# A change to a kernel

A Trainium2 kernel in raw Bass. Each change is traced through the code before it is run; then its result is given, and at the end why.

## The inputs

From the reference program:

~~~python
D_MODEL = 1024
BATCH = 1
SEQ = 256
DEPTH = 1
DEC_BATCH = 1
DEC_SEQ = 64
PAST_LEN = 512
CHUNK = 64
HEAD_DIM = 64
MIX_DIM = D_MODEL
ATT_DIM = MIX_DIM // 2
N_HEADS = ATT_DIM // HEAD_DIM
N_KV_HEADS = max(1, N_HEADS // 4)
Q_PER_KV = N_HEADS // N_KV_HEADS
KV_DIM = N_KV_HEADS * HEAD_DIM
CONV_DIM = MIX_DIM - ATT_DIM
CONV_W = 3
WINDOW = 128
WIN_CHUNKS = WINDOW // CHUNK
IN_DIM = ATT_DIM + 2 * KV_DIM + 3 * CONV_DIM
SPLITS = (ATT_DIM, ATT_DIM + KV_DIM, ATT_DIM + 2 * KV_DIM,
          ATT_DIM + 2 * KV_DIM + CONV_DIM, ATT_DIM + 2 * KV_DIM + 2 * CONV_DIM)
N_EXPERTS = 32
TOP_K = 4
D_FF = D_MODEL
SWIGLU_LIMIT = 7.0
SWIGLU_ALPHA = 1.702
ROW_BLOCK = 128
EPS = 1e-6
NEG = -1e30
kernel_name = 'hybrid_swa_sink_shortconv_moe_stream_step'
_drawn_inputs = setup_inputs
def setup_inputs(seed: int = 0) -> dict:
    key = jax.random.key(seed)
    ks = jax.random.split(key, 19)
    win_cache = min(WINDOW, PAST_LEN)
    def nrm(k, shape, scale=1.0):
        return jax.random.normal(k, shape, jnp.float32) * scale
    return {
        'x_prompt': nrm(ks[0], (BATCH, SEQ, D_MODEL)),
        'x_sample': nrm(ks[1], (DEC_BATCH, DEC_SEQ, D_MODEL)),
        'cache_k': nrm(ks[2], (DEPTH, DEC_BATCH, win_cache, N_KV_HEADS, HEAD_DIM)),
        'cache_v': nrm(ks[3], (DEPTH, DEC_BATCH, win_cache, N_KV_HEADS, HEAD_DIM)),
        'state_conv': nrm(ks[4], (DEPTH, DEC_BATCH, CONV_W - 1, CONV_DIM)),
        'norm1_g': 1.0 + nrm(ks[5], (DEPTH, D_MODEL), 0.1),
        'w_in': nrm(ks[6], (DEPTH, D_MODEL, IN_DIM), D_MODEL ** -0.5),
        'q_norm_g': 1.0 + nrm(ks[7], (DEPTH, HEAD_DIM), 0.1),
        'k_norm_g': 1.0 + nrm(ks[8], (DEPTH, HEAD_DIM), 0.1),
        'sinks': nrm(ks[9], (DEPTH, N_HEADS), 1.0),
        'conv_w': nrm(ks[10], (DEPTH, CONV_W, CONV_DIM), CONV_W ** -0.5),
        'w_out': nrm(ks[11], (DEPTH, MIX_DIM, D_MODEL), MIX_DIM ** -0.5),
        'norm2_g': 1.0 + nrm(ks[12], (DEPTH, D_MODEL), 0.1),
        'w_router': nrm(ks[13], (DEPTH, D_MODEL, N_EXPERTS), D_MODEL ** -0.5),
        'b_router': nrm(ks[14], (DEPTH, N_EXPERTS), 0.01),
        'w_gu': nrm(ks[15], (DEPTH, N_EXPERTS, D_MODEL, 2 * D_FF), D_MODEL ** -0.5),
        'b_gu': nrm(ks[16], (DEPTH, N_EXPERTS, 2 * D_FF), 0.01),
        'w_down': nrm(ks[17], (DEPTH, N_EXPERTS, D_FF, D_MODEL), D_FF ** -0.5),
        'b_down': nrm(ks[18], (DEPTH, N_EXPERTS, D_MODEL), 0.01),
    }
def setup_inputs(seed=0):
    import zlib
    import numpy as np
    out = dict(_drawn_inputs(seed))
    spreads = {}
    factors = {'q_norm_g': 2.719, 'sinks': 8.0, 'b_gu': 8.0, 'b_down': 8.0}
    for name, (base, spread) in spreads.items():
        noise = np.random.default_rng([zlib.crc32(name.encode()), seed]).standard_normal(out[name].shape)
        drawn = base * np.exp(spread * noise) if base else spread * noise
        out[name] = __import__('jax').numpy.asarray(drawn.astype(out[name].dtype))
    for name, factor in factors.items():
        out[name] = (out[name] * factor).astype(out[name].dtype)
    return out
~~~

## The kernel

This version passes the check below. Parts that the changes do not touch are left out, as marked.

~~~python
from contextlib import ExitStack
import concourse.bass as bass
from concourse import mybir
ALU = mybir.AluOpType
ACT = mybir.ActivationFunctionType
AX = mybir.AxisListType
F32 = mybir.dt.float32
F32R = mybir.dt.float32r
I32 = mybir.dt.int32
P = 128
CHUNK = 64
HEAD_DIM = 64
TOP_K = 4
EPS = 1e-6
LIMIT = 7.0
ALPHA = 1.702
CAP = 64
NO_LOGIT = 3.0e38
def hybrid_layer_kernel(nc, x_prompt, x_sample, cache_k, cache_v, state_conv, norm1_g, w_in, q_norm_g,
# ... lines 20 to 22 left out
    SEQ, D = x_prompt.shape[1:]
    DEC = x_sample.shape[1]
# ... lines 25 to 27 left out
    KV = NKV * HEAD_DIM
    ATT = NH * HEAD_DIM
    CONV = conv_w.shape[2]
    CW = conv_w.shape[1]
    WIN = cache_k.shape[2]
    NE = w_router.shape[2]
    FF = w_down.shape[2]
    KT = D // P
    FT = FF // P
    CT = CONV // P
    TOK = SEQ + DEC
    NT = 3
    TT = [(0, P), (P, P), (2 * P, DEC)]
    HALF = D // 2
# ... lines 42 to 46 left out
    PAIRS = NE // 2
    ROUNDS = -(-TOK // CAP)
    FLAT = 2 * FF
    GUC, DNC = KT, FT * D // FLAT
    CH = GUC + DNC
    FPC = FLAT // D
    RING = 17
# ... lines 54 to 57 left out
    with ctx:
        def sb(name, shape, dt=F32):
            return ctx.enter_context(nc.sbuf_tensor(name, shape, dt))
        class Region:
# ... lines 62 to 66 left out
            def put(self, name, *shape, dt=F32, at=None, rows=P):
                size = 4
                for d in shape:
                    size *= d
                at = self.at if at is None else at
                assert at % 32 == 0 and at + size <= self.size, (self.name, name, at + size)
                self.at = at + -(-size // 32) * 32
                return nc.alloc_sbuf_tensor_at(name, [rows, *shape], dt, offset=self.base + at)
        def sem(name):
            return ctx.enter_context(nc.semaphore(name))
        ps = ctx.enter_context(nc.psum_tensor("ps", [P, 8, 512], F32))
# ... lines 78 to 83 left out
        ring = ring_region.put("ring", RING, FLAT)
# ... lines 85 to 89 left out
        BCH_SLOTS = ring_region.at // SLOT
        w_o = ring_region.put("w_o", MIX, D)
        mixT = ring_region.put("mixT", MIX, TOK)
        uT = ring_region.put("uT", CT, UW)
        bias_rows = ring_region.put("bias_rows", 2 * FF, rows=NE, at=15 * SLOT)
# ... lines 95 to 107 stand in the diff
        ohT_last = work_region.put("ohT_last", NT * P, dt=F32R, at=32768)
        v_nat = work_region.put("v_nat", NT, KV, at=0)
        k_out = work_region.put("k_out", 2, KV)
        ck_nat = work_region.put("ck_nat", KV)
        cv_nat = work_region.put("cv_nat", KV)
# ... lines 113 to 117 left out
        qT = work_region.put("qT", NCH, NH // NKV, CHUNK, at=20480)
        kT = work_region.put("kT", TOK)
        c_sb = work_region.put("c_sb", TOK)
        probsT = work_region.put("probsT", 2, 512, at=28672)
        qk_sq = work_region.put("qk_sq", 1 + QT, TOK, at=32768)
# ... lines 123 to 130 stand in the diff
        head_ones = sb("head_ones", [P, P])
        row_ids = sb("row_ids", [P, CAP])
        eps = sb("eps", [P, 1])
        vec = sb("vec", [P, NV])
        sink_row = sb("sink_row", [P, NH])
# ... lines 136 to 139 left out
        hn = sb("hn", [P, NT, D])
# ... lines 141 to 151 left out
        sel = sb("sel", [P, NT, NE])
        neg_top = sb("neg_top", [P, NT])
        gates = sb("gates", [P, NT, NE])
        gsum = sb("gsum", [P, NT])
        rank = sb("rank", [P, NT, NE])
# ... lines 157 to 164 stand in the diff
        b_down_in, sink_in, router_in = sem("b_down_in"), sem("sink_in"), sem("router_in")
        vec_in, bias_in, ck_in, cv_in = (sem(n) for n in ("vec_in", "bias_in", "ck_in", "cv_in"))
        chunk_in = [sem(f"chunk_in{q}") for q in range(RING)]
        chunk_used = sem("chunk_used")
        kv_stored = sem("kv_stored")
        y_stored = sem("y_stored")
        zeroed, consts, eps_set, heads_set = sem("zeroed"), sem("consts"), sem("eps_set"), sem("heads_set")
        router_set, conv_pad = sem("router_set"), sem("conv_pad")
        x_sumsq, x_std, x_rstd, x_scaled = (sem(n) for n in ("x_sumsq", "x_std", "x_rstd", "x_scaled"))
        vec_turned, vec_ready = sem("vec_turned"), sem("vec_ready")
        bias_turned, bias_ready = sem("bias_turned"), sem("bias_ready")
        x_turned, xnT_ready = sem("x_turned"), sem("xnT_ready")
        qk_done, qk_squared, head_ss, head_std, head_rstd, qk_ready = (sem(n) for n in (
            "qk_done", "qk_squared", "head_ss", "head_std", "head_rstd", "qk_ready"))
        v_done, v_ready = sem("v_done"), sem("v_ready")
        bch_done, c_copied, u_ready, cv_step, conv_mixed = (sem(n) for n in (
            "bch_done", "c_copied", "u_ready", "cv_step", "conv_mixed"))
        sink_set, scores_done, smx_step, smx_neg, exp_done, probs_ready = (sem(n) for n in (
            "sink_set", "scores_done", "smx_step", "smx_neg", "exp_done", "probs_ready"))
        probs_turned, probsT_ready, att_done, att_mixed = (sem(n) for n in (
            "probs_turned", "probsT_ready", "att_done", "att_mixed"))
        k_turned, k_out_ready, u_turned, u_out_ready = (sem(n) for n in (
            "k_turned", "k_out_ready", "u_turned", "u_out_ready"))
        out_done, h_ready, h_sumsq, h_std, h_rstd, hn_ready = (sem(n) for n in (
            "out_done", "h_ready", "h_sumsq", "h_std", "h_rstd", "hn_ready"))
        hn_turned, hnT_ready, logits_done = sem("hn_turned"), sem("hnT_ready"), sem("logits_done")
        route, top_ready, gexp_done, sel_ready, ranked, rank_ready = (sem(n) for n in (
# ... lines 192 to 204 stand in the diff
        scattered, last_but_one, added, y_ready = (sem(n) for n in ("scattered", "last_but_one", "added", "y_ready"))
        B_VEC = 5
        XT_BANK = [(0, 1), (2, 3), (4,)]
        QK_BANK = [3, 4, 5, 0, 1]
# ... lines 209 to 216 left out
        LG = ps[:, 3:3 + NT, 0:NE]
        RK = ps[:, 6, 0:2 * NE].rearrange("p (t e) -> p t e", t=2)
        RK_LAST = ps[:, 4, 0:2 * NE].rearrange("p (t e) -> p t e", t=2)
        def turned_h(t):
            n = TT[t][1]
# ... lines 222 to 236 stand in the diff
        for j in range(PAIRS + 1):
            if j < PAIRS:
                ORDER += [(2 * j + s, c) for c in range(GUC) for s in range(2)]
            if j > 0:
                ORDER += [(2 * j - 2 + s, c) for c in range(GUC, CH) for s in range(2)]
        NTH = {ec: n for n, ec in enumerate(ORDER)}
        ALL = len(ORDER)
        def used_up_to(e, c):
            return NTH[(e, c)] + 1
# ... lines 246 to 250 left out
        def key_window(c):
            if c == SAMPLE:
                return 0, WIN + DEC
            first = max(0, c - WIN // CHUNK)
            return (first % 2) * CHUNK, (c + 1 - first) * CHUNK
        def features(part, f):
            m, a = f // FPC, f % FPC
            first = part * FF + m * FPC * P + a
            return slice(first, first + FPC * (P - 1) + 1, FPC)
# ... lines 260 to 280 left out
        def _(sp):
            def load(e, c, slot, arrived):
                src = gu_dram[e, c] if c < GUC else dn_dram[e, c - GUC]
# ... lines 284 to 314 left out
            def again(n, e):
                sp.wait_ge(chunk_used, n * CH + ALL - CH)
# ... lines 317 to 321 left out
        def _(pool):
            pool.memset(ident[:, :], 0.0).then_inc(zeroed, 1)
            pool.memset(ones[:, :], 1.0).then_inc(zeroed, 1)
            pool.wait_ge(zeroed, 2)
            pool.affine_select(out=ident[:, :], in_=ident[:, :], compare_op=ALU.not_equal, fill=1.0,
                               base=0, pattern=[[-1, P]], channel_multiplier=1).then_inc(consts, 1)
            pool.affine_select(out=before[:, :], in_=ones[:, :], compare_op=ALU.is_gt, fill=0.0,
                               base=0, pattern=[[1, P]], channel_multiplier=-1).then_inc(consts, 1)
# ... lines 330 to 335 stand in the diff
            pool.dma_start(rows_of(new_k_sample)[0:roll, :], ck_nat[DEC:WIN, :]).then_inc(kv_stored, 16)
            pool.wait_ge(cv_in, 16)
            pool.dma_start(rows_of(new_v_sample)[0:roll, :], cv_nat[DEC:WIN, :]).then_inc(kv_stored, 16)
            pool.wait_ge(v_ready, 2)
            pool.dma_start(rows_of(new_v_prompt), v_nat[:, 1, :]).then_inc(kv_stored, 16)
            pool.dma_start(rows_of(new_v_sample)[roll:WIN, :], v_nat[0:DEC, 2, :]).then_inc(kv_stored, 16)
            pool.wait_ge(k_out_ready, 2)
            pool.dma_start(rows_of(new_k_prompt), k_out[:, 0, :]).then_inc(kv_stored, 16)
            pool.dma_start(rows_of(new_k_sample)[roll:WIN, :], k_out[0:DEC, 1, :]).then_inc(kv_stored, 16)
            pool.wait_ge(bch_done, 3 * CT)
            pool.dma_start(g2[:, :], norm2_g.to_broadcast([P, D])).then_inc(router_in, 16)
            pool.dma_start(b_rt[:, :], b_router.to_broadcast([P, NE])).then_inc(router_in, 16)
            pool.dma_start(w_rt[:, :, :], w_router.rearrange("l (k p) e -> p (l k) e", p=P)).then_inc(router_in, 16)
# ... lines 349 to 355 stand in the diff
            mm = nc.tensor.matmul
            pe.wait_ge(consts, 3)
            for t, (_, n) in enumerate(TT):
# ... lines 359 to 364 left out
                if t == 0:
                    pe.wait_ge(vec_in, 16 * 7)
                    nc.tensor.transpose(ps[:, B_VEC, 0:NV], vec_rows[:, :], ident[0:NV, 0:NV]).then_inc(vec_turned, 1)
                    pe.wait_ge(ck_in, 16)
                    nc.tensor.transpose(ps[:, B_VEC, P:2 * P], ck_nat[:, :], ident[:, :]).then_inc(vec_turned, 1)
# ... lines 370 to 387 left out
            for i in range(1 + QT):
                if i == 2:
                    pe.wait_ge(vec_ready, 2)
                for k in range(KT):
                    cols = w_qkv[:, k, ATT:ATT + KV] if i == 0 else w_qkv[:, k, (i - 1) * P:i * P]
# ... lines 393 to 462 left out
            for n in range(3 * CT):
                j, part = n // 3, n % 3
# ... lines 465 to 499 left out
            def project_out(t, halves=(0, 1), tiles=range(MIX)):
                t0, n = TT[t]
# ... lines 502 to 510 left out
            def logits(t):
# ... lines 512 to 524 left out
                for k in range(KT):
                    last = mm(LG[0:n, t, :], hnT[:, k, 0:n], w_rt[:, k, :], start=(k == 0), stop=(k == KT - 1))
                last.then_inc(logits_done, 1)
            def ranks(out, counted, t0, nt):
                mm(out[:, :, :], ones[:, :], sel_sum[:, t0:t0 + counted, :], start=True, stop=False,
# ... lines 530 to 547 stand in the diff
            project_out(2, (0,))
            logits(1)
            project_out(2, (1,), range(MIX // 2))
            pe.wait_ge(sel_ready, 2)
            ranks(RK, 2, 0, 2)
# ... lines 553 to 579 stand in the diff
            def down(j, m, hid=he, out=Y):
                first, second = NTH[(2 * j, GUC + m)], NTH[(2 * j + 1, GUC + m)]
                for n in (first, second):
                    pe.wait_ge(chunk_in[n % RING], arrivals(n))
                for a in range(FPC):
                    for half in range(2):
                        f = FPC * m + a
                        cols = slice(a * D + half * HALF, a * D + (half + 1) * HALF)
                        even = mm(out[0:CAP, half, :], hid[:, f, 0:CAP], ring[:, first % RING, cols],
                                  start=(f == 0), stop=(f == FT - 1))
                        odd = mm(out[CAP:P, half, :], hid[:, f, CAP:P], ring[:, second % RING, cols],
# ... lines 591 to 680 stand in the diff
                    t, half = u // 2, u % 2
                    last = mm(ps[:, LAST_BANK[u], :], to[:, t * P:(t + 1) * P], y[:, half * HALF:(half + 1) * HALF],
                              start=start, stop=stop, skip_group_check=True)
                    if stop:
                        last.then_inc(scattered, 1)
                return last
            pe.wait_ge(he_ready, PAIRS)
            pe.wait_ge(u_biased, PAIRS)
# ... lines 689 to 698 stand in the diff
                    scatter_last(y_lo, ohT, False, False).then_inc(last_but_one, 1)
            pe.wait_ge(yh_ready, PAIRS)
            scatter_last(y_hi, ohT_last, False, False)
            pe.wait_ge(yl_ready, PAIRS)
            scatter_last(y_lo, ohT_last, False, True)
# ... lines 704 to 721 stand in the diff
                    for a in range(FPC):
                        for half in range(2):
                            f = FPC * m + a
                            last = mm(Y[0:CAP, half, :], he[:, f, 0:CAP],
                                      ring[:, GUC + m, a * D + half * HALF:a * D + (half + 1) * HALF],
                                      start=(f == 0), stop=(f == FT - 1))
                    last.then_inc(chunk_used, 1)
                pe.wait_ge(ohT_ready, n + PAIRS)
                pe.wait_ge(yl_ready, n + PAIRS)
                for u in range(2 * NT):
                    t, half = u // 2, u % 2
# ... lines 733 to 739 stand in the diff
        @block.scalar
        def _(act):
            A = nc.scalar.activation
            rows = vec_rows
            act.dma_start(rows[V_G1:V_G1 + KT, :], norm1_g.rearrange("l (k p) -> (l k) p", p=P)).then_inc(vec_in, 16)
            act.dma_start(rows[V_CONV:V_CONV + CW * CT, :],
                           conv_w.rearrange("l w (c p) -> (l w c) p", p=P)).then_inc(vec_in, 16)
            for g in range(2):
                half = slice(g * HEAD_DIM, (g + 1) * HEAD_DIM)
                act.dma_start(rows[V_QG:V_QG + 1, half], q_norm_g).then_inc(vec_in, 16)
                act.dma_start(rows[V_KG:V_KG + 1, half], k_norm_g).then_inc(vec_in, 16)
# ... lines 751 to 782 left out
            def exps(c):
                off, n = key_window(c)
                act.wait_ge(smx_neg, 2 * (c + 1))
                for b in range(4):
                    A(probs[:, b, off:off + n], SC[:, b, off:off + n], ACT.Exp, bias=smx[:, 2, b:b + 1],
                      scale=HEAD_DIM ** -0.5, accum_out=smx[:, 4, b:b + 1]).then_inc(exp_done, 1)
# ... lines 789 to 826 left out
            def copy_hnT(t):
# ... lines 828 to 831 left out
                nc.scalar.copy(hnT[:, :, 0:n], turned_h(t)).then_inc(hnT_ready, 1)
# ... lines 833 to 835 left out
            copy_hnT(1)
            rms_h(2)
            copy_hnT(2)
# ... lines 839 to 899 stand in the diff
            V = nc.vector
            V.memset(eps[:, :], EPS).then_inc(eps_set, 1)
            dve.wait_ge(consts, 3)
# ... lines 903 to 930 left out
            for i in range(1 + QT):
# ... lines 932 to 938 left out
                for a in range(2):
                    head = 2 * (i - 1) + a
                    g, j = head // (NH // NKV), head % (NH // NKV)
                    src = slice(a * HEAD_DIM, (a + 1) * HEAD_DIM)
# ... lines 943 to 1014 left out
            def norm_h(t):
                _, n = TT[t]
                for half in range(2):
                    cols = slice(half * HALF, (half + 1) * HALF)
# ... lines 1019 to 1044 left out
            def rank_tiles(tiles, told):
                dve.wait_ge(ranked, told)
                src = RK[:, :, :] if told == 1 else RK_LAST[:, 0:1, :]
# ... lines 1048 to 1073 left out
            rank_tiles(slice(2, NT), 2).then_inc(oh_ready, 1)
            V.tensor_copy(counts[:, :], RK_LAST[:, 1, :]).then_inc(counts_ready, 1)
            then(V.tensor_reduce(most[:, :], RK_LAST[:, 1, :], AX.X, ALU.max))
            V.tensor_copy(most_i[:, :], most[:, :]).then_inc(counts_ready, 1)
            dve.wait_ge(counts_ready, 2)
            V.memset(smx[:, 0, 0:1], 0.0).then_inc(rank_ready, 1)
            def mark(e, experts=2):
                return V.tensor_tensor(
# ... lines 1082 to 1161 stand in the diff
                V.memset(smx[:, 0, 2:3], 0.0)
# ... lines 1163 to 1177 stand in the diff
        'sinks', 'conv_w', 'w_out', 'norm2_g', 'w_router', 'b_router', 'w_gu', 'b_gu', 'w_down', 'b_down']
_OUTS = [(1, 256, 1024), (1, 64, 1024), (1, 1, 128, 2, 64), (1, 1, 128, 2, 64), (1, 1, 2, 512),
         (1, 1, 128, 2, 64), (1, 1, 128, 2, 64), (1, 1, 2, 512)]
# ... lines 1181 to 1191 left out
    for i, shape in enumerate(_OUTS):
# ... lines 1193 to 1197 left out
~~~

## The check

Each version is built for the chip and then run in the instruction-level simulator with its race detector on. The run must end, and the outputs must be finite and agree with the reference within bounds. A version can fail by a data race, a semaphore race, a deadlock, NaN or inf, wrong values, a read of memory that it has not written, or a refusal by the build. The simulator fills memory that was never written with NaN and refuses most reads of bytes that still belong to an earlier tile.

## Change 1, to the kernel above

~~~diff
--- before.py
+++ after.py
@@ -95,13 +95,14 @@
         work_region = Region("work_region", 39936)
         xT = [work_region.put(f"xT{b}", KT, 2 * CAP) for b in range(2)]
         gu_sb = work_region.put("gu_sb", FLAT)
-        sg = work_region.put("sg", FT, 2 * CAP)
+        b_dn = work_region.put("b_dn", D, rows=NE)
         he = work_region.put("he", FT, 2 * CAP)
         y_hi = work_region.put("y_hi", D, dt=F32R)
         y_lo = work_region.put("y_lo", D, dt=F32R)
-        xe = work_region.put("xe", D)
         oh = work_region.put("oh", NT, 2, CAP)
+        ohg = work_region.put("ohg", NT, 2, CAP)
         ohT = work_region.put("ohT", NT * P, dt=F32R)
+        gatesT = work_region.put("gatesT", NT * P, rows=NE)
         ge = work_region.put("ge", FT, 2 * CAP, at=8192)
         ue = work_region.put("ue", FT, 2 * CAP)
         he_last = work_region.put("he_last", FT, 2 * CAP, at=0)
@@ -123,8 +124,6 @@
         junk = work_region.put("junk", D, at=28672)
         hnT = work_region.put("hnT", KT, P, at=8192)
         g2 = work_region.put("g2", D)
-        gatesT = work_region.put("gatesT", NT * P, rows=NE)
-        b_dn = work_region.put("b_dn", D, rows=NE, at=24576)
         ident = sb("ident", [P, P])
         ones = sb("ones", [P, P])
         before = sb("before", [P, P])
@@ -157,8 +156,7 @@
         counts = sb("counts", [P, NE], I32)
         most = sb("most", [P, 1])
         most_i = sb("most_i", [P, 1], I32)
-        gate_col = sb("gate_col", [P, NT])
-        gate_row = sb("gate_row", [P, 2])
+        gate_row = sb("gate_row", [P, 1])
         x_in = [sem(f"x_in{t}") for t in range(2)]
         wqkv_in, wch_in, wb_in, wo_in = sem("wqkv_in"), sem("wch_in"), sem("wb_in"), sem("wo_in")
         first_marked = sem("first_marked")
@@ -192,13 +190,12 @@
             "route", "top_ready", "gexp_done", "sel_ready", "ranked", "rank_ready"))
         counts_ready = sem("counts_ready")
         rows_moved, round_set = sem("rows_moved"), sem("round_set")
-        gates_turned, gatesT_ready, b_spread, b_added = (sem(n) for n in (
-            "gates_turned", "gatesT_ready", "b_spread", "b_added"))
-        oh_ready, oh_again, oh_turned, ohT_ready = (sem(n) for n in (
-            "oh_ready", "oh_again", "oh_turned", "ohT_ready"))
-        xe_done, xe_copied, xe_turned, xT_ready = (sem(n) for n in (
-            "xe_done", "xe_copied", "xe_turned", "xT_ready"))
-        gu_copied, gu_turned = sem("gu_copied"), sem("gu_turned")
+        gates_turned, gatesT_ready = sem("gates_turned"), sem("gatesT_ready")
+        oh_ready, ohg_step, ohg_ready, oh_turned, gate_ready, ohT_ready = (sem(n) for n in (
+            "oh_ready", "ohg_step", "ohg_ready", "oh_turned", "gate_ready", "ohT_ready"))
+        gathered, xT_front, xT_back = sem("gathered"), sem("xT_front"), sem("xT_back")
+        hn_padded = sem("hn_padded")
+        g_copied, u_copied, gu_turned = sem("g_copied"), sem("u_copied"), sem("gu_turned")
         g_biased, g_ready, u_biased, u_clipped, sig_ready, gs_ready, he_ready = (sem(n) for n in (
             "g_biased", "g_ready", "u_biased", "u_clipped", "sig_ready", "gs_ready", "he_ready"))
         yh_ready, yl_ready = sem("yh_ready"), sem("yl_ready")
@@ -222,15 +219,19 @@
             if t < 2:
                 return ps[:, 0:2, :].rearrange("p a (k t) -> p (a k) t", t=n)
             return ps[:, 3, :].rearrange("p (k t) -> p k t", t=n)
-        GU = ps[:, 0:4, :]
-        TU = ps[:, 0:4, :].rearrange("p a n -> p (a n)").rearrange("p (a f c) -> p a f c", a=2, c=2 * CAP)
-        Y = ps[:, 4:6, :]
-        XE_FIRST = ps[:, 0:2, :]
-        XE = ps[:, 4:6, :]
-        XT = ps[:, 4:6, :].rearrange("p a n -> p (a n)").rearrange("p (k c) -> p k c", c=2 * CAP)
-        OT = ps[:, 6, :]
-        Y_LAST = ps[:, 0:2, :]
-        LAST_BANK = [2, 3, 4, 5, 6, 7]
+        def gu_banks(j):
+            return ps[:, 0:4, :] if j == 0 else ps[:, 4:8, :]
+        def by_feature(banks):
+            return banks.rearrange("p a n -> p (a n)").rearrange("p (a f c) -> p a f c", a=2, c=2 * CAP)
+        def gathered_banks(j):
+            first = (0, 4)[j] if j < 2 else 2
+            return ps[:, first:first + 2, :].rearrange("p a n -> p (a n)").rearrange("p (k c) -> p k c", c=2 * CAP)
+        Y = ps[:, 2:4, :]
+        OT = ps[:, 1, :]
+        GT = ps[0:NE, 7, 0:NT * P]
+        Y_LAST = ps[:, 4:6, :]
+        LAST_BANK = [2, 3, 0, 1, 6, 7]
+        BIASED = 6
         gu_dram = w_gu.rearrange("l e (k p) f -> (l e) k p f", p=P)
         dn_dram = w_down.rearrange("l e (m p a) n -> (l e) m p (a n)", a=FPC, p=P)
         ORDER = []
@@ -330,6 +331,8 @@
             pool.iota(row_ids[:, :], pattern=[[1, CAP]], base=0, channel_multiplier=0,
                       allow_small_or_imprecise_dtypes=True).then_inc(consts, 1)
             pool.dma_start(bias_rows[:, :], b_gu[0]).then_inc(bias_in, 16)
+            pool.wait_ge(consts, 3)
+            pool.memset(hn[DEC:P, NT - 1, :], 0.0).then_inc(hn_padded, 1)
             roll = WIN - DEC
             rows_of = lambda a: a[0, 0].rearrange("t h d -> t (h d)")
             pool.wait_ge(ck_in, 16)
@@ -349,7 +352,7 @@
             pool.wait_ge(u_out_ready, 2)
             pool.dma_start(new_conv_prompt[0, 0], u_out[:, 0, :]).then_inc(kv_stored, 16)
             pool.dma_start(new_conv_sample[0, 0], u_out[:, 1, :]).then_inc(kv_stored, 16)
-            pool.wait_ge(out_done, 2 * NT)
+            pool.wait_ge(counts_ready, 2)
             pool.dma_start(b_dn[:, :], b_down[0]).then_inc(b_down_in, 16)
         @block.tensor
         def _(pe):
@@ -530,18 +533,14 @@
                    skip_group_check=True)
                 mm(out[:, 0:nt, :], before[:, :], sel[:, t0:t0 + nt, :], start=False, stop=True,
                    skip_group_check=True).then_inc(ranked, 1)
-            def gather(out, halves, tiles=range(NT)):
-                for half in halves:
+            def gather(j, half, tiles=range(NT)):
+                out = gathered_banks(j)
+                for k in range(half * KT // 2, (half + 1) * KT // 2):
                     for t in tiles:
-                        m = TT[t][1]
-                        last = mm(out[:, half, :], oh[0:m, t, :, :].rearrange("p s c -> p (s c)"),
-                                  hn[0:m, t, half * HALF:(half + 1) * HALF], start=(t == 0), stop=(t == NT - 1),
-                                  skip_group_check=True)
+                        last = mm(out[:, k, :], hn[:, t, k * P:(k + 1) * P],
+                                  oh[:, t, :, :].rearrange("p s c -> p (s c)"),
+                                  start=(t == 0 and k % (KT // 2) == 0), stop=(t == NT - 1), skip_group_check=True)
                 return last
-            def turn_xe():
-                for k in range(KT):
-                    last = nc.tensor.transpose(XT[:, k, :], xe[:, k * P:(k + 1) * P], ident[:, :])
-                last.then_inc(xe_turned, 1)
             project_out(0)
             project_out(1)
             logits(0)
@@ -553,27 +552,29 @@
             project_out(2, (1,), range(MIX // 2, MIX))
             pe.wait_ge(hnT_ready, 2)
             pe.wait_ge(first_marked, 1)
-            gather(XE_FIRST, (0, 1), (0, 1))
+            pe.wait_ge(hn_padded, 1)
+            for half in range(2):
+                gather(0, half, (0, 1))
             logits(2)
             pe.wait_ge(sel_ready, NT)
             ranks(RK_LAST, 2, 2, 1)
             pe.wait_ge(oh_ready, 1)
-            gather(XE_FIRST, (0, 1), (2,)).then_inc(xe_done, 1)
-            pe.wait_ge(rank_ready, 1)
-            for t in range(NT):
-                last = nc.tensor.transpose(ps[0:NE, 7, t * P:(t + 1) * P], gates[:, t, :], ident[:, :])
-            last.then_inc(gates_turned, 1)
-            pe.wait_ge(xe_copied, 1)
-            turn_xe()
+            for half in range(2):
+                gather(0, half, (2,)).then_inc(gathered, 1)
+            def turn_gates():
+                pe.wait_ge(rank_ready, 1)
+                for t in range(NT):
+                    last = nc.tensor.transpose(GT[:, t * P:(t + 1) * P], gates[:, t, :], ident[:, :])
+                last.then_inc(gates_turned, 1)
             def gate_up(j, k):
                 first, second = NTH[(2 * j, k)], NTH[(2 * j + 1, k)]
                 for n in (first, second):
                     pe.wait_ge(chunk_in[n % RING], arrivals(n))
                 for n in range(FLAT // 512):
                     cols = slice(n * 512, (n + 1) * 512)
-                    even = mm(GU[0:CAP, n, :], xT[j % 2][:, k, 0:CAP], ring[:, first % RING, cols],
+                    even = mm(gu_banks(j)[0:CAP, n, :], xT[j % 2][:, k, 0:CAP], ring[:, first % RING, cols],
                               start=(k == 0), stop=(k == KT - 1))
-                    odd = mm(GU[CAP:P, n, :], xT[j % 2][:, k, CAP:P], ring[:, second % RING, cols],
+                    odd = mm(gu_banks(j)[CAP:P, n, :], xT[j % 2][:, k, CAP:P], ring[:, second % RING, cols],
                              start=(k == 0), stop=(k == KT - 1))
                 even.then_inc(chunk_used, 1)
                 odd.then_inc(chunk_used, 1)
@@ -591,90 +592,75 @@
                                  start=(f == 0), stop=(f == FT - 1))
                 even.then_inc(chunk_used, 1)
                 odd.then_inc(chunk_used, 1)
-            def turn_gu(told):
-                pe.wait_ge(gu_copied, told)
-                for part in range(2):
+            def turn_gu(told, banks):
+                for part, copied in enumerate((g_copied, u_copied)):
+                    pe.wait_ge(copied, told)
                     for f in range(FT):
-                        last = nc.tensor.transpose(TU[:, part, f, :], gu_sb[:, features(part, f)], ident[:, :])
+                        last = nc.tensor.transpose(by_feature(banks)[:, part, f, :], gu_sb[:, features(part, f)],
+                                                   ident[:, :])
                     last.then_inc(gu_turned, 1)
-            def turn_oh(cols):
+            def turn_oh(told):
+                pe.wait_ge(ohg_ready, told)
                 for t in range(NT):
-                    nc.tensor.transpose(OT[:, t * P:(t + 1) * P], oh[:, t, :, :].rearrange("p s c -> p (s c)"),
-                                        ident[:, :])
-                for t in range(NT):
-                    m = TT[t][1]
-                    gate = cols(t, m)
-                    w = gate.shape[-1]
-                    last = mm(OT[:, NT * P:NT * P + w], oh[0:m, t, :, :].rearrange("p s c -> p (s c)"), gate,
-                              start=(t == 0), stop=(t == NT - 1), skip_group_check=True)
+                    last = nc.tensor.transpose(OT[:, t * P:(t + 1) * P], ohg[:, t, :, :].rearrange("p s c -> p (s c)"),
+                                               ident[:, :])
                 last.then_inc(oh_turned, 1)
-            def turn_pair(p):
-                turn_oh(lambda t, m: gates[0:m, t, 2 * p:2 * p + 2])
-            def scatter(u):
+            def scatter(j, u):
                 t, half = u // 2, u % 2
+                cols = slice(half * HALF, (half + 1) * HALF)
                 for y in (y_hi, y_lo):
-                    last = mm(ps[:, 6 + half, :], ohT[:, t * P:(t + 1) * P], y[:, half * HALF:(half + 1) * HALF],
-                              start=(y is y_hi), stop=(y is y_lo))
+                    last = mm(ps[:, half, :], ohT[:, t * P:(t + 1) * P], y[:, cols],
+                              start=(y is y_hi), stop=(y is y_lo and j != BIASED), skip_group_check=True)
+                if j == BIASED:
+                    last = mm(ps[:, half, :], gatesT[:, t * P:(t + 1) * P], b_dn[:, cols], start=False, stop=True,
+                              skip_group_check=True)
                 last.then_inc(scattered, 1)
-            def spread_b_down(u):
-                t, half = u // 2, u % 2
-                t0, m = t * P, TT[t][1]
-                if u == 0:
-                    pe.wait_ge(gatesT_ready, 1)
-                    pe.wait_ge(b_down_in, 16)
-                if u >= 2:
-                    pe.wait_ge(b_added, u - 1)
-                mm(ps[0:m, 6 + half, :], gatesT[:, t0:t0 + m], b_dn[:, half * HALF:(half + 1) * HALF],
-                   start=True, stop=True).then_inc(b_spread, 1)
             for j in range(PAIRS):
-                pe.wait_ge(xT_ready, j + 1)
-                if j == 0:
-                    pe.wait_ge(gatesT_ready, 1)
-                else:
+                pe.wait_ge(xT_front, j + 1)
+                pe.wait_ge(xT_back, j + 1)
+                if j >= 2:
                     pe.wait_ge(u_biased, j)
                 for k in range(GUC):
                     gate_up(j, k)
-                    if k in (1, 2) and j + 1 < PAIRS:
+                    if k == 1:
+                        if j == 0:
+                            turn_gates()
+                        if j == 1:
+                            turn_gu(1, gu_banks(0))
+                    if k in (1, 3, 5) and j >= 2:
                         if k == 1:
+                            pe.wait_ge(ohT_ready, j - 1)
+                            pe.wait_ge(yl_ready, j - 1)
+                            if j - 2 == BIASED:
+                                pe.wait_ge(gatesT_ready, 1)
+                                pe.wait_ge(b_down_in, 16)
+                        else:
+                            pe.wait_ge(added, 2 * NT * (j - 2) + k - 1)
+                        scatter(j - 2, k - 1)
+                        scatter(j - 2, k)
+                    if k in (3, 5) and j + 1 < PAIRS:
+                        if k == 3:
                             pe.wait_ge(oh_ready, j + 2)
-                            if j >= 2:
-                                pe.wait_ge(yl_ready, j - 1)
-                        last = gather(XE, (k - 1,))
-                        if k == 2:
-                            last.then_inc(xe_done, 1)
-                    if k == 4 and j + 1 < PAIRS:
-                        pe.wait_ge(xe_copied, j + 2)
-                        turn_xe()
-                    if j >= 2 and 1 <= k <= 2 * NT:
-                        u = k - 1
-                        if u == 0:
-                            pe.wait_ge(yl_ready, j - 1)
-                            pe.wait_ge(ohT_ready, j - 1)
-                        if u >= 2:
-                            pe.wait_ge(added, 2 * NT * (j - 2) + u - 1)
-                        scatter(u)
-                    if j == 0 and 1 <= k <= 2 * NT:
-                        spread_b_down(k - 1)
+                            if j == 1:
+                                pe.wait_ge(u_biased, 1)
+                        gather(j + 1, (k - 3) // 2).then_inc(gathered, 1)
                 if j == 0:
-                    pe.wait_ge(xT_ready, 2)
-                    turn_gu(1)
                     continue
                 pe.wait_ge(he_ready, j)
                 if j + 1 < PAIRS:
-                    pe.wait_ge(xT_ready, j + 2)
+                    pe.wait_ge(xT_front, j + 2)
+                    pe.wait_ge(xT_back, j + 2)
                 else:
                     pe.wait_ge(yl_ready, j - 1)
                 for m in range(DNC):
                     down(j - 1, m)
                     if m == 0:
-                        turn_gu(j + 1)
-                    if m == 1:
-                        pe.wait_ge(oh_again, j)
+                        turn_gu(j + 1, gu_banks(j))
                         if j == 1:
-                            pe.wait_ge(b_added, 2 * NT)
+                            pe.wait_ge(u_biased, 1)
                         else:
                             pe.wait_ge(added, 2 * NT * (j - 1))
-                        turn_pair(j - 1)
+                        turn_oh(j)
             L = PAIRS - 1
             def scatter_last(y, to, start, stop):
                 for u in range(2 * NT):
@@ -689,10 +675,8 @@
             for m in range(DNC):
                 down(L, m, he_last, Y_LAST)
                 if m == 0:
-                    pe.wait_ge(oh_again, PAIRS)
                     pe.wait_ge(ohT_ready, L)
-                    turn_pair(L)
-                if m == 2:
+                    turn_oh(PAIRS)
                     pe.wait_ge(yl_ready, L)
                     pe.wait_ge(ohT_ready, PAIRS)
                     scatter_last(y_hi, ohT, True, False)
@@ -704,18 +688,19 @@
             def again(n, e):
                 pe.wait_ge(added, n * 2 * NT + 2 * NT * (PAIRS - 2))
                 pe.wait_ge(oh_ready, n + PAIRS)
-                gather(XE, (0, 1)).then_inc(xe_done, 1)
-                turn_oh(lambda t, m: gate_col[0:m, t:t + 1])
-                pe.wait_ge(xe_copied, n + PAIRS)
-                turn_xe()
-                pe.wait_ge(xT_ready, n + PAIRS)
+                for half in range(2):
+                    gather(PAIRS, half).then_inc(gathered, 1)
+                turn_oh(n + PAIRS)
+                pe.wait_ge(xT_front, n + PAIRS)
+                pe.wait_ge(xT_back, n + PAIRS)
+                GU = gu_banks(PAIRS)
                 for k in range(GUC):
                     pe.wait_ge(chunk_in[k], n * 16 + 16 * late_arrivals(k))
                     for c in range(FLAT // 512):
                         last = mm(GU[0:CAP, c, :], xT[0][:, k, 0:CAP], ring[:, k, c * 512:(c + 1) * 512],
                                   start=(k == 0), stop=(k == KT - 1))
                     last.then_inc(chunk_used, 1)
-                turn_gu(n + PAIRS)
+                turn_gu(n + PAIRS, GU)
                 pe.wait_ge(he_ready, n + PAIRS)
                 for m in range(DNC):
                     pe.wait_ge(chunk_in[GUC + m], n * 16 + 16 * late_arrivals(GUC + m))
@@ -733,7 +718,7 @@
                     if u >= 2:
                         pe.wait_ge(added, n * 2 * NT + 2 * NT * (PAIRS - 2) + u - 1)
                     for y in (y_hi, y_lo):
-                        last = mm(ps[:, 6 + half, :], ohT[0:CAP, t * P:(t + 1) * P],
+                        last = mm(ps[:, half, :], ohT[0:CAP, t * P:(t + 1) * P],
                                   y[0:CAP, half * HALF:(half + 1) * HALF], start=(y is y_hi), stop=(y is y_lo))
                     last.then_inc(scattered, 1)
             further_rounds(pe, again)
@@ -839,61 +824,52 @@
             act.wait_ge(top_ready, NT)
             for t in range(NT):
                 A(gates[:, t, :], lg[:, t, :], ACT.Exp, bias=neg_top[:, t:t + 1]).then_inc(gexp_done, 1)
-            def copy_xe(told, src):
-                act.wait_ge(xe_done, told)
-                nc.scalar.copy(xe[:, :], src.rearrange("p a n -> p (a n)")).then_inc(xe_copied, 1)
-            def copy_gu():
-                nc.scalar.copy(gu_sb[:, :], GU.rearrange("p a n -> p (a n)")).then_inc(gu_copied, 1)
-            def sigmoid(told):
+            def copy_xT(told, j):
+                act.wait_ge(gathered, 2 * told - 1)
+                nc.scalar.copy(xT[j % 2][:, 0:KT // 2, :], gathered_banks(j)[:, 0:KT // 2, :]).then_inc(xT_front, 1)
+            def copy_g(banks):
+                nc.scalar.copy(gu_sb[:, 0:FF], banks[:, 0:2, :].rearrange("p a n -> p (a n)")).then_inc(g_copied, 1)
+            def sigmoid(told, j):
                 act.wait_ge(g_ready, told)
-                A(sg[:, :, :], ge[:, :, :], ACT.Sigmoid, scale=ALPHA).then_inc(sig_ready, 1)
-            def copy_ohT(told, b, to):
-                act.wait_ge(oh_turned, told)
-                nc.scalar.copy(to[:, :], OT[:, 0:NT * P])
-                for s in range(2):
-                    half = slice(s * CAP, (s + 1) * CAP)
-                    last = nc.scalar.copy(gate_row[half, b:b + 1], OT[half, NT * P + s:NT * P + s + 1])
-                last.then_inc(ohT_ready, 1)
-            def scale_y(told, b, rows):
-                act.wait_ge(ohT_ready, told)
-                A(y_hi[:, :], rows.rearrange("p a n -> p (a n)"), ACT.Copy, scale=gate_row[:, b:b + 1]
+                A(xT[j % 2][:, :, :], ge[:, :, :], ACT.Sigmoid, scale=ALPHA).then_inc(sig_ready, 1)
+            def scale_y(told, rows):
+                act.wait_ge(gate_ready, told)
+                A(y_hi[:, :], rows.rearrange("p a n -> p (a n)"), ACT.Copy, scale=gate_row[:, 0:1]
                   ).then_inc(yh_ready, 1)
-            copy_xe(1, XE_FIRST)
-            act.wait_ge(gates_turned, 1)
-            nc.scalar.copy(gatesT[:, :], ps[0:NE, 7, 0:NT * P]).then_inc(gatesT_ready, 1)
+            copy_xT(1, 0)
             for j in range(PAIRS):
+                if j == 0:
+                    act.wait_ge(gates_turned, 1)
+                    nc.scalar.copy(gatesT[:, :], GT).then_inc(gatesT_ready, 1)
+                if j >= 1:
+                    sigmoid(j, j - 1)
                 if j >= 2:
                     act.wait_ge(chunk_used, used_up_to(2 * j - 3, CH - 1))
                     act.wait_ge(scattered, 2 * NT * (j - 2))
-                    scale_y(j - 1, j % 2, Y)
-                if j >= 1:
-                    sigmoid(j)
+                    scale_y(j - 1, Y)
                 if j + 1 < PAIRS:
-                    copy_xe(j + 2, XE)
+                    if j >= 1:
+                        act.wait_ge(he_ready, j)
+                    copy_xT(j + 2, j + 1)
                 act.wait_ge(chunk_used, used_up_to(2 * j + 1, GUC - 1))
                 if j >= 1:
                     act.wait_ge(he_ready, j)
-                copy_gu()
-                if j >= 1:
-                    act.wait_ge(scattered, 2 * NT * (j - 1))
-                    copy_ohT(j, (j - 1) % 2, ohT)
-            sigmoid(PAIRS)
+                copy_g(gu_banks(j))
+            sigmoid(PAIRS, PAIRS - 1)
             act.wait_ge(chunk_used, used_up_to(NE - 3, CH - 1))
             act.wait_ge(scattered, 2 * NT * (PAIRS - 2))
-            scale_y(PAIRS - 1, PAIRS % 2, Y)
-            copy_ohT(PAIRS, (PAIRS - 1) % 2, ohT_last)
+            scale_y(PAIRS - 1, Y)
             act.wait_ge(chunk_used, ALL)
             act.wait_ge(last_but_one, 1)
-            scale_y(PAIRS, (PAIRS - 1) % 2, Y_LAST)
+            scale_y(PAIRS, Y_LAST)
             def again(n, e):
                 act.wait_ge(scattered, n * 2 * NT + 2 * NT * (PAIRS - 2))
-                copy_xe(n + PAIRS, XE)
-                copy_ohT(n + PAIRS, 0, ohT)
+                copy_xT(n + PAIRS, PAIRS)
                 act.wait_ge(chunk_used, n * CH + ALL - DNC)
-                copy_gu()
-                sigmoid(n + PAIRS)
+                copy_g(gu_banks(PAIRS))
+                sigmoid(n + PAIRS, PAIRS)
                 act.wait_ge(chunk_used, n * CH + ALL)
-                scale_y(n + PAIRS, 0, Y)
+                scale_y(n + PAIRS, Y)
             further_rounds(act, again)
         @block.vector
         def _(dve):
@@ -1082,80 +1058,110 @@
                     oh[:, :, 0:experts, :],
                     row_ids[:, :].unsqueeze(1).unsqueeze(1).to_broadcast([P, NT, experts, CAP]),
                     rank[:, :, bass.ds(e, experts)].unsqueeze(3).to_broadcast([P, NT, experts, CAP]), ALU.is_equal)
-            def copy_xT(told, b):
-                dve.wait_ge(xe_turned, told)
-                V.tensor_copy(xT[b][:, :, :], XT).then_inc(xT_ready, 1)
-            def gate_and_up(told, e, experts=2):
+            def mark_gates(told, e, experts=2):
+                V.tensor_tensor(
+                    ohg[:, :, 0:experts, :],
+                    row_ids[:, :].unsqueeze(1).unsqueeze(1).to_broadcast([P, NT, experts, CAP]),
+                    rank[:, :, bass.ds(e, experts)].unsqueeze(3).to_broadcast([P, NT, experts, CAP]), ALU.is_equal
+                    ).then_inc(ohg_step, 1)
+                dve.wait_ge(ohg_step, told)
+                V.tensor_tensor(ohg[:, :, 0:experts, :], ohg[:, :, 0:experts, :],
+                                gates[:, :, bass.ds(e, experts)].unsqueeze(3).to_broadcast([P, NT, experts, CAP]),
+                                ALU.mult).then_inc(ohg_ready, 1)
+            def split_ohT(told, to):
+                dve.wait_ge(oh_turned, told)
+                V.tensor_reduce(gate_row[:, :], OT[:, 0:NT * P], AX.X, ALU.add).then_inc(gate_ready, 1)
+                V.tensor_scalar(to[:, :], OT[:, 0:NT * P], 0.0, None, ALU.is_gt).then_inc(ohT_ready, 1)
+            def copy_xT(told, j):
+                dve.wait_ge(gathered, 2 * told)
+                V.tensor_copy(xT[j % 2][:, KT // 2:KT, :], gathered_banks(j)[:, KT // 2:KT, :]).then_inc(xT_back, 1)
+            def copy_u(banks):
+                V.tensor_copy(gu_sb[:, FF:FLAT], banks[:, 2:4, :].rearrange("p a n -> p (a n)")).then_inc(u_copied, 1)
+            def gate_and_up(told, banks, e, experts=2):
                 each = 2 * CAP // experts
                 def biased(part, to):
                     to_e = to[:, :, :].rearrange("p f (s c) -> p f s c", c=each)
                     bias = b_guT[:, part * FT:(part + 1) * FT, bass.ds(e, experts)].unsqueeze(3)
-                    return V.tensor_tensor(to_e, TU[:, part, :, :].rearrange("p f (s c) -> p f s c", c=each),
+                    return V.tensor_tensor(to_e,
+                                           by_feature(banks)[:, part, :, :].rearrange("p f (s c) -> p f s c", c=each),
                                            bias.to_broadcast([P, FT, experts, each]), ALU.add)
                 dve.wait_ge(gu_turned, 2 * told - 1)
                 biased(0, ge).then_inc(g_biased, 1)
+                dve.wait_ge(g_biased, told)
+                V.tensor_scalar(ge[:, :, :], ge[:, :, :], LIMIT, None, ALU.min).then_inc(g_ready, 1)
                 dve.wait_ge(gu_turned, 2 * told)
                 biased(1, ue).then_inc(u_biased, 1)
-                dve.wait_ge(g_biased, told)
-                V.tensor_scalar(ge[:, :, :], ge[:, :, :], LIMIT, None, ALU.min).then_inc(g_ready, 1)
                 dve.wait_ge(u_biased, told)
                 V.tensor_scalar(ue[:, :, :], ue[:, :, :], LIMIT, -LIMIT, ALU.min, ALU.max).then_inc(u_clipped, 1)
-            def hidden(told, to=he):
+            def hidden(told, j, to=he):
+                sg = xT[j % 2]
                 dve.wait_ge(sig_ready, told)
                 V.tensor_tensor(sg[:, :, :], ge[:, :, :], sg[:, :, :], ALU.mult).then_inc(gs_ready, 1)
                 dve.wait_ge(u_clipped, told)
                 dve.wait_ge(gs_ready, told)
                 V.scalar_tensor_tensor(out=to[:, :, :], in0=ue[:, :, :], scalar=1.0, in1=sg[:, :, :],
                                        op0=ALU.add, op1=ALU.mult).then_inc(he_ready, 1)
-            def split_yl(told, b, rows):
+            def split_yl(told, rows):
                 dve.wait_ge(yh_ready, told)
                 V.scalar_tensor_tensor(out=y_lo[:, :], in0=rows.rearrange("p a n -> p (a n)"),
-                                       scalar=gate_row[:, b:b + 1], in1=y_hi[:, :],
+                                       scalar=gate_row[:, 0:1], in1=y_hi[:, :],
                                        op0=ALU.mult, op1=ALU.subtract).then_inc(yl_ready, 1)
-            def add_rows(done, told, base, u, bank):
+            def add_rows(base, u, bank):
                 t, half = u // 2, u % 2
                 _, m = TT[t]
                 cols = slice(half * HALF, (half + 1) * HALF)
-                dve.wait_ge(done, base + u + 1)
-                V.tensor_tensor(x[0:m, t, cols], ps[0:m, bank, :], x[0:m, t, cols], ALU.add).then_inc(told, 1)
+                dve.wait_ge(scattered, base + u + 1)
+                V.tensor_tensor(x[0:m, t, cols], ps[0:m, bank, :], x[0:m, t, cols], ALU.add).then_inc(added, 1)
             dve.wait_ge(kv_stored, 8 * 16)
             copy_xT(1, 0)
             for j in range(PAIRS):
                 if j + 1 < PAIRS:
-                    dve.wait_ge(xe_done, j + 1)
-                    if j >= 2:
-                        dve.wait_ge(oh_turned, j - 1)
+                    dve.wait_ge(gathered, 2 * (j + 1))
                     mark(2 * j + 2).then_inc(oh_ready, 1)
-                if j >= 2:
-                    dve.wait_ge(scattered, 2 * NT * (j - 2))
-                    split_yl(j - 1, j % 2, Y)
+                if j == 1:
+                    gate_and_up(1, gu_banks(0), 0)
                 if j >= 1:
                     if j >= 2:
                         dve.wait_ge(chunk_used, used_up_to(2 * j - 3, CH - 1))
-                    hidden(j)
-                for u in range(2 * NT):
-                    if u == 3 and j + 1 < PAIRS:
-                        copy_xT(j + 2, (j + 1) % 2)
-                    if j == 0:
-                        add_rows(b_spread, b_added, 0, u, 6 + u % 2)
+                    hidden(j, j - 1)
+                if j >= 2:
+                    dve.wait_ge(gate_ready, j - 1)
+                    dve.wait_ge(scattered, 2 * NT * (j - 2))
+                    split_yl(j - 1, Y)
+                    for u in range(2 * NT):
+                        add_rows(2 * NT * (j - 2), u, u % 2)
+                if j + 1 < PAIRS:
+                    if j >= 1:
+                        dve.wait_ge(he_ready, j)
+                    copy_xT(j + 2, j + 1)
+                if j >= 1:
                     if j >= 2:
-                        add_rows(scattered, added, 2 * NT * (j - 2), u, 6 + u % 2)
+                        dve.wait_ge(oh_turned, j - 1)
+                    mark_gates(j, 2 * j - 2)
+                dve.wait_ge(chunk_used, used_up_to(2 * j + 1, GUC - 1))
                 if j >= 1:
-                    if j + 1 < PAIRS:
-                        dve.wait_ge(xe_done, j + 2)
-                    else:
-                        dve.wait_ge(oh_turned, j - 1)
-                    mark(2 * j - 2).then_inc(oh_again, 1)
-                gate_and_up(j + 1, 2 * j)
+                    dve.wait_ge(he_ready, j)
+                copy_u(gu_banks(j))
+                if j >= 1:
+                    gate_and_up(j + 1, gu_banks(j), 2 * j)
+                    dve.wait_ge(scattered, 2 * NT * (j - 1))
+                    if j >= 2:
+                        dve.wait_ge(yl_ready, j - 1)
+                        dve.wait_ge(yh_ready, j - 1)
+                    split_ohT(j, ohT)
             dve.wait_ge(oh_turned, PAIRS - 1)
-            mark(NE - 2).then_inc(oh_again, 1)
-            hidden(PAIRS, he_last)
+            mark_gates(PAIRS, NE - 2)
+            hidden(PAIRS, PAIRS - 1, he_last)
+            dve.wait_ge(gate_ready, PAIRS - 1)
             dve.wait_ge(scattered, 2 * NT * (PAIRS - 2))
-            split_yl(PAIRS - 1, PAIRS % 2, Y)
+            split_yl(PAIRS - 1, Y)
+            dve.wait_ge(yl_ready, PAIRS - 1)
+            split_ohT(PAIRS, ohT_last)
+            dve.wait_ge(gate_ready, PAIRS)
             dve.wait_ge(last_but_one, 1)
-            split_yl(PAIRS, (PAIRS - 1) % 2, Y_LAST)
+            split_yl(PAIRS, Y_LAST)
             for u in range(2 * NT):
-                add_rows(scattered, added, 2 * NT * (PAIRS - 2), u, LAST_BANK[u])
+                add_rows(2 * NT * (PAIRS - 2), u, LAST_BANK[u])
             def next_round(q):
                 V.tensor_scalar(row_ids[:, :], row_ids[:, :], float(CAP), None, ALU.add).then_inc(round_set, 1)
                 dve.wait_ge(round_set, q)
@@ -1163,15 +1169,18 @@
             def again(n, e):
                 dve.wait_ge(added, n * 2 * NT + 2 * NT * (PAIRS - 2))
                 dve.wait_ge(oh_turned, n + PAIRS - 1)
-                mark(e, 1)
-                V.tensor_copy(gate_col[:, :], gates[:, :, bass.ds(e, 1)].rearrange("p t o -> p (t o)")
-                              ).then_inc(oh_ready, 1)
-                copy_xT(n + PAIRS, 0)
-                gate_and_up(n + PAIRS, e, 1)
-                hidden(n + PAIRS)
-                split_yl(n + PAIRS, 0, Y)
+                mark(e, 1).then_inc(oh_ready, 1)
+                mark_gates(n + PAIRS, e, 1)
+                copy_xT(n + PAIRS, PAIRS)
+                split_ohT(n + PAIRS, ohT)
+                dve.wait_ge(chunk_used, n * CH + ALL - DNC)
+                copy_u(gu_banks(PAIRS))
+                gate_and_up(n + PAIRS, gu_banks(PAIRS), e, 1)
+                hidden(n + PAIRS, PAIRS)
+                dve.wait_ge(gate_ready, n + PAIRS)
+                split_yl(n + PAIRS, Y)
                 for u in range(2 * NT):
-                    add_rows(scattered, added, n * 2 * NT + 2 * NT * (PAIRS - 2), u, 6 + u % 2)
+                    add_rows(n * 2 * NT + 2 * NT * (PAIRS - 2), u, u % 2)
             further_rounds(dve, again, next_round, at_start=lambda: dve.wait_ge(y_stored, 16 * NT),
                            at_end=lambda: V.memset(smx[:, 0, 1:2], 0.0).then_inc(y_ready, 2 * NT))
 _INS = ['x_prompt', 'x_sample', 'cache_k', 'cache_v', 'state_conv', 'norm1_g', 'w_in', 'q_norm_g', 'k_norm_g',
~~~

### Trace

1. Hunks in order.
- Region: `sg` and `xe` go. `b_dn`, `ohg` and `gatesT` come in, and the late `gatesT`/`b_dn` placements go.
- `gate_col` goes and `gate_row` becomes `[P, 1]`.
- Semaphores are regrouped: `gathered`, `xT_front`, `xT_back`, `hn_padded`, `g_copied`, `u_copied`, `ohg_step`, `ohg_ready`, `gate_ready`.
- PSUM: `gu_banks` alternates 0-3 (pair 0) and 4-7. `gathered_banks` gives 0, 4, then 2. `Y` is 2-3, `OT` 1, `GT` 7, `Y_LAST` 4-5.
- Pool: pads `hn` rows 64..127 of tile 2, and loads `b_dn` after `counts_ready`.
- PE: `gather` makes xT directly. `turn_xe`, the gate matmul and `spread_b_down` go, and the bias rides on `scatter` at pair 6.
- ACT: copies the front half of xT, g and gatesT, and runs the sigmoid into xT.
- DVE: copies the back half of xT and u, and runs `mark_gates` and `split_ohT`.
- Further rounds follow the same forms.

2. Space, in bytes. xT 0..8192, gu_sb ..16384, b_dn ..20480, he ..24576, y_hi ..28672, y_lo ..32768, oh ..34304, ohg ..35840, ohT ..37376, gatesT ..38912. The limit is 39936, so it fits. `ohT_last` at 32768 now lies exactly on `oh`. The last main-loop `gather` is pair 15, issued in j=14, and `split_ohT(PAIRS, ohT_last)` comes after `oh_turned` 16, so the overlay is ordered.

3. Gather arithmetic. `lhsT = hn[:, t, k*P:...]` and `rhs = oh` give [features, slots] at `out[:, k, :]`, which is the xT layout. Start is set at t=0 for k=0 and k=4, once per 2 KiB bank. Columns k=1..3 then find clear bits and overwrite, and t=1, 2 accumulate. For pair 0, tiles 0 and 1 run for both halves and tile 2 comes later with no start, so sums are kept. Banks 0-1 are not used between by LG (3-5) or RK_LAST (4).

4. Do all 128 rows of tile 2 hold data? `pool.memset(hn[DEC:P, NT - 1, :], 0.0)` precedes `hn_padded`, which PE waits on. `oh` is marked over all P rows from `rank`, and `gates` was already transposed over all rows. Zero times a finite value closes it.

5. PSUM, j=0. `gate_up(0)` writes banks 0-3 after both xT halves are copied. `turn_gates` writes bank 7. `gather(1)` at k=3, 5 writes banks 4-5 after `oh_ready` 2, which follows the DVE reads of RK_LAST. `gate_up(1)` reuses bank 7 with no wait on `gatesT_ready`. It does wait `xT_front >= 2`, which ACT raises in `copy_xT(2, 1)`, after the gatesT copy on its FIFO queue. That orders bank 7.

6. PSUM, j=1. `turn_gu(1, gu_banks(0))` writes banks 0-1 after `g_copied` 1 and 2-3 after `u_copied` 1. `gather(2)` into 2-3 waits `u_biased` 1. `down(0)` into `Y` waits `xT_front`/`xT_back` 3. `turn_oh(1)` writes bank 1 after `u_biased` 1, and `biased(0, ge)` precedes that on DVE. No conflict.

7. PSUM, j=8. At k=1, `yl_ready` 7 and `ohT_ready` 7 are waited, then scatter of pair 6 adds `gatesT`/`b_dn` to banks 0-1. Units 2, 3 wait `added` 36+2, and 4, 5 wait 36+4. `gather(9)` into 2-3 follows `yl_ready` 7, so Y is spent. `turn_oh(8)` waits `added` 6*7=42, the full count for pair 6. The bias enters once per unit, only there.

8. Progress. ACT at j=1 does sigmoid, then waits `he_ready` 1 before `copy_xT(3, 2)`. DVE at j=1 does `gate_and_up(1)`, then `hidden`, fed by that sigmoid. PE supplies `gathered` 5, 6 at k=3, 5 without needing either xT 3. At j=2, `split_yl(1)` needs `yh_ready` 1 and `gate_ready` 1, the latter raised at j=1 by `split_ohT(1)` from `oh_turned` 1. At j=15 no gather is asked. No cycle appears.

9. Overlays on gu_sb and xT. `ge` (8192..12288) replaces the g half after `gu_turned` 2*told-1, and `features(0, f)` stays within that half. The sigmoid goes to `xT[(j-1)%2]`, last read by `gate_up(j-1)`, which finished before `g_ready` j. The next copy into that buffer waits `he_ready` j. Ordered.

10. Gate values. The transpose of `ohg` has at most one nonzero per slot row, so `tensor_reduce` yields the gate and `is_gt` 0 yields the one-hot. `split_ohT(PAIRS, ...)` rewrites `gate_row` only after `yl_ready` 15, which follows `yh_ready` 15. Operands are one PSUM input each, which is legal.

11. The first writes to xT against older tenants of those bytes. `v_nat` is put at=0: NT*KV*4 = 3*128*4 = 1536 bytes. `k_out` follows at 1536..2560. Pool sends them out with `pool.dma_start(rows_of(new_v_prompt), v_nat[:, 1, :]).then_inc(kv_stored, 16)` and the k_out stores. The DMAs read those bytes until `kv_stored` reaches its count. The only printed wait that meets it is on DVE: `dve.wait_ge(kv_stored, 8 * 16)`, just before `copy_xT(1, 0)`.

12. Who wrote xT[0] first before the change? DVE alone, behind that wait, while ACT's first copy went to `xe` at 32768. After it, ACT runs `act.wait_ge(gathered, 2 * told - 1)`, i.e. `gathered >= 1`, and then `nc.scalar.copy(xT[j % 2][:, 0:KT // 2, :], ...)`, bytes 0..2048. This covers v_nat and half of k_out.

13. Does `gathered` 1 carry the store completion? PE raises it after `oh_ready` 1, `hn_padded`, `first_marked` and `sel_ready`. DVE raises `oh_ready` 1 after `rank_tiles(slice(2, NT), 2)`, above its `kv_stored` wait in program order. `hn_padded` is raised by Pool before any store is issued. `counts_ready` is not in the chain and comes before the wait too. Could `router_in`, issued later on Pool's queue, imply it? The Trainium skill's page "DMA: Bandwidth & Descriptors" says DMAs on one queue are not ordered in completion and only the full semaphore count tells. So the DMA reads of v_nat and k_out and the ACT write have no order on the printed lines.

14. Could an omitted ACT line wait on `kv_stored`? Lines 789 to 835 are partly left out. In the passing code ACT wrote nothing visible below 8192 ahead of DVE's wait, so none was needed there. The diff adds none.

15. Remaining: the `b_dn` load at 16384..20480 now waits `counts_ready` 2. Its earlier tenants include the unseen lines 113 to 117, so nothing is claimed. The last-pair banks 4-5 (`Y_LAST`) are written after `u_biased` 16, and `LAST_BANK` 2, 3 after `yl_ready` 15. Both are ordered.

16. Weighing: counts, banks, space and values hold. The one fault found is ACT's `copy_xT(1, 0)` writing bytes 0..2048 while output DMAs of `v_nat`/`k_out` are ordered only against DVE. It is met at the first expert pair, and no other fault precedes it. In time the stores may well be done, but no semaphore says so to ACT. The race detector is expected to report a data race, the remaining doubt being an unseen wait.

Verdict before the run: it fails with a data race (chance of passing: 17 in 100).

### Result

The version passed the check.

## Why change 1 passed

A near version failed with a data race:

~~~text
RaceCondition: Serialization hazard (Pool instruction with Q7 core 4 writing SBUF partitions 64-79 then Pool instruction with Q7 core 0 writing SBUF partitions 64-79): the earlier instruction is Pool instruction #10 and engine Pool is only synchronized with Pool instructions through #6 when the current instruction issues; two Q7 cores both reading, or both writing, the same 16 SBUF partitions at the same time can corrupt data and hang the Pool engine (seen on trn2 hardware). Make the Pool engine wait for the earlier instruction's completion before it issues the current one.
Earlier instruction:
[cut]
~~~

From that version to this one:

~~~diff
--- before.py
+++ after.py
@@ -157,5 +157,4 @@
         most = sb("most", [P, 1])
         most_i = sb("most_i", [P, 1], I32)
-        gate_col = sb("gate_col", [P, NT])
         gate_row = sb("gate_row", [P, 1])
         x_in = [sem(f"x_in{t}") for t in range(2)]
@@ -333,4 +332,5 @@
                       allow_small_or_imprecise_dtypes=True).then_inc(consts, 1)
             pool.dma_start(bias_rows[:, :], b_gu[0]).then_inc(bias_in, 16)
+            pool.wait_ge(consts, 3)
             pool.memset(hn[DEC:P, NT - 1, :], 0.0).then_inc(hn_padded, 1)
             roll = WIN - DEC
~~~

The easiest place to break was the new `pool.memset(hn[DEC:P, NT - 1, :], 0.0)`. It starts at partition 64, so its Q7 core 0 writes partitions 64-79. The full-height Pool instructions just before it write those partitions with core 4. The near version lacked `pool.wait_ge(consts, 3)`. Its message names that pair: core 4, then core 0, on 64-79, with Pool synchronized only through #6. The earlier instruction, #10, is likely the `iota` of `row_ids`. The three `consts` increments come from the two `affine_select`s and this `iota`, so waiting for 3 completes all of them. The rule is in the message, and the trn2 hazard is real. Dropping `gate_col` has no bearing.

The `v_nat`/`k_out` overlay also holds, likely as follows. The Pool queue issues their stores before the `router_in` loads, and `logits(2)` reads `w_rt` before `gathered` can rise. The DMA page says that when a later descriptor on one queue of one engine completes, an earlier one has finished reading. The stores only read these bytes. The wait on `router_in` is not printed. That this chain is what satisfied the checker is an inference.

The trace in hindsight. Step 13 went wrong. It dismissed `router_in` because DMAs on one queue "are not ordered in completion". That concerns writes. The hazard here was ACT overwriting bytes that stores were reading, and the same page guarantees the earlier reads once a later descriptor on that queue and engine completes. The printed order fits this, though the wait on `router_in` itself is not printed: both `v_nat` stores and both `k_out` stores come before the `w_rt` load, and `logits(2)` uses `w_rt` ahead of `gather(0, half, (2,))`. Step 16 carried the error on by calling the output DMAs "ordered only against DVE". What step 14 says of the ACT lines stands, but it looked only for a wait on `kv_stored` and not for an order through `router_in`. Step 1 also misdescribes `gu_banks` as alternating: pair 0 alone uses banks 0-3, and every later pair uses 4-7.

Step 4 judged the `hn` memset only by the data PE would read. No step compared its start partition with the preceding full-height Pool instructions. So the real risk and its guard, `pool.wait_ge(consts, 3)`, went unexamined, although step 1 listed the pad. The recounted bytes, banks and semaphore values in steps 2 to 10 stand.

To carry over. When a Pool compute instruction starting at a nonzero partition is added, check that Pool waits for earlier Pool instructions touching those partitions. When a write reuses the source of a DMA, check whether a later awaited DMA on the same queue and engines already proves the read finished.
